# A change to a kernel

A Trainium2 kernel in Tile. Each change is traced through the code before it is run; then its result is given, and at the end why.

## The inputs

From the reference program:

~~~python
D_MODEL = 2048
BATCH = 1
SEQ = 512
DEPTH = 1
DEC_BATCH = 8
DEC_SEQ = 1
PAST_LEN = 2048
PAGE_SIZE = 128
N_HEADS = 8
N_KV_HEADS = 2
HEAD_DIM = 128
Q_PER_KV = N_HEADS // N_KV_HEADS
ATTN_WIDTH = N_HEADS * HEAD_DIM
KV_WIDTH = N_KV_HEADS * HEAD_DIM
IDX_HEADS = 16
IDX_DIM = 128
TOPK_MAX = 256
Q_BLOCK = 128
GMLP_WIDTH = 1024
GMLP_GROUPS = 8
GMLP_GROUP_DIM = GMLP_WIDTH // GMLP_GROUPS
CHUNK = 128
RMS_EPS = 1e-6
LN_EPS = 1e-5
SPLIT_SIZES = (ATTN_WIDTH, KV_WIDTH, KV_WIDTH, IDX_HEADS * IDX_DIM, IDX_HEADS, IDX_DIM, ATTN_WIDTH,
               GMLP_WIDTH, GMLP_WIDTH, GMLP_WIDTH, D_MODEL, D_MODEL)
IN_WIDTH = sum(SPLIT_SIZES)
kernel_name = "dsa_gmlp_gated_hybrid_step"
_first_inputs = setup_inputs
_narrow_inputs = setup_inputs
~~~

The reference program's inputs, by name, type and shape:

~~~text
x_prompt: float32 [1, 512, 2048]
x_sample: float32 [8, 1, 2048]
cache_k: float32 [1, 160, 128, 2, 128]
cache_v: float32 [1, 160, 128, 2, 128]
cache_k_idx: float32 [1, 160, 128, 128]
page_table: int32 [8, 16]
norm_in_g: float32 [1, 2048]
w_in: float32 [1, 2048, 11920]
w_proj_a: float32 [1, 1024, 2048]
w_proj_b: float32 [1, 1024, 2048]
w_out: float32 [1, 2048, 2048]
ln_g: float32 [1, 1024]
ln_b: float32 [1, 1024]
w_spatial: float32 [1, 8, 128, 128]
b_spatial: float32 [1, 8, 128]
norm_f_g: float32 [2048]
~~~

## The kernel

This version passes the check below. Parts that the changes do not touch are left out, as marked.

~~~python
from concourse import mybir
import concourse.bass as bass
import concourse.tile as tile
from concourse.masks import make_identity
from concourse._compat import with_exitstack
F32 = mybir.dt.float32
F32R = mybir.dt.float32r
I32 = mybir.dt.int32
U32 = mybir.dt.uint32
AF = mybir.ActivationFunctionType
ALU = mybir.AluOpType
AX = mybir.AxisListType
P = 128
D = 2048
NS = 8
S = 512
T = NS + S
HALF = T // 2
KT = D // P
# ... lines 20 to 28 left out
C_ZA, C_U, C_VB, C_ZB, C_GA, C_GB = 3728, 4752, 5776, 6800, 7824, 9872
SCALE = HD ** -0.5
WSCALE = (NIH ** -0.5) * (HD ** -0.5)
NEG = -1.0e30
GONE = -3.0e38
SLOTS = 37
STEPS = 16
LOOK = 2
SLOOK = 3
NQI = T - P
# ... lines 39 to 44 stand in the diff
DVE_SHARE = 0.95
DVE_MOST = 4000.0
def pos(c):
    return (c - 1) % NB
def off(c):
    return NS + P * pos(c)
@with_exitstack
def kernel_body(
    ctx, tc, x_prompt, x_sample, cache_k, cache_v, cache_k_idx, page_table, norm_in_g, w_in,
    w_proj_a, w_proj_b, w_out, ln_g, ln_b, w_spatial, b_spatial, norm_f_g,
    y_prompt, y_sample, new_k_p, new_v_p, new_ki_p, new_k_s, new_v_s, new_ki_s, new_gv_s,
):
    nc = tc.nc
    V = {"dve": 0.0, "credit": 0.0}
    class Counted:
        def __getattr__(self, name):
            f = getattr(nc.vector, name)
            def g(out, *a, **k):
# ... lines 63 to 68 left out
                elif name in ("max", "bn_stats", "tensor_reduce"):
                    src = k.get("in_", a[0] if a else None)
                    n = 1
                    for d in src.shape[1:]:
                        n *= d
                V["dve"] += (100 if name in ("max", "max_index", "match_replace") else 70) + n * (0.6 if name in ("tensor_scalar", "tensor_copy") else 1.042)
                return f(out, *a, **k)
            return g
    vec = Counted()
    const = ctx.enter_context(tc.tile_pool(name="const", bufs=1))
    hpool = ctx.enter_context(tc.tile_pool(name="hpool", bufs=1))
    wraw = ctx.enter_context(tc.tile_pool(name="wraw", bufs=3))
# ... lines 81 to 103 stand in the diff
    ys = y_sample.rearrange("b o d -> (b o) d")
    w_in2 = w_in[0]
    def TT(name, shape=(P, T), dt=F32):
        return pools["t"].tile(list(shape), dt, tag="t", name=name)
    def SB(name, shape=(P, 512)):
        return pss.tile(list(shape), F32, tag="s", name=name)
    def f32(ap):
        return ap.bitcast(F32)
    def mm3(out, ah, al, bh, bl, start, stop):
        nc.tensor.matmul(out, lhsT=ah, rhs=bh, start=start, stop=False)
        nc.tensor.matmul(out, lhsT=ah, rhs=bl, start=False, stop=False)
        nc.tensor.matmul(out, lhsT=al, rhs=bh, start=False, stop=stop)
    def sub(out, a, b):
        vec.tensor_tensor(out, a, b, op=ALU.subtract)
    def add(out, a, b):
        vec.tensor_tensor(out, a, b, op=ALU.add)
    def mul(out, a, b):
        vec.tensor_tensor(out, a, b, op=ALU.mult)
    def hilo(hi, lo, src):
        nc.scalar.activation(hi, src, AF.Copy)
        sub(lo, src, f32(hi))
    def halves(t):
        return t.rearrange("p (a n) -> p a n", a=2)
# ... lines 127 to 132 left out
    gT = const.tile([P, KT], F32, name="gT")
# ... lines 134 to 151 left out
    def group(ap, col, nk, rhs, evacs, cuts=((0, HALF, 0, 0), (HALF, T, 1, 0)), rows=False, at=(0, P), width=2 * P):
        groups.append((ap, col, nk, rhs, evacs, cuts, rows, at, width))
    hT_hi = hpool.tile([P, KT, T], F32R, name="hT_hi")
    hT_lo = hpool.tile([P, KT, T], F32R, name="hT_lo")
# ... lines 156 to 161 left out
    state = {"raw": 0, "ps": None}
    def sgroup(ap, col, forms, func, after):
        groups.append(dict(ap=ap, col=col, forms=forms, func=func, after=after))
    SEVEN = (1, 5, 7, 3, 2, 6, 4)
    def build():
        for g in groups:
            if isinstance(g, dict):
                r0 = len(raws)
                for kc in range(2):
                    raws.append((g["ap"], g["col"], kc, 2 * P))
                one = {}
                for step, f in enumerate(SEVEN):
                    chunks.append(dict(seven=True, rows=False, raw=r0, step=step, f=f, last=True, new=True, group=g, one=one, cuts=((0, HALF, 0, 0),)))
# ... lines 175 to 177 left out
            for kc in range(n):
                raws.append((ap, col, kc, width))
            if rows:
                for c in (None,) + ROWS:
                    for kq in range(2 * n):
                        chunks.append(dict(rows=True, raw=r0 + kq // 2, kq=kq, first=kq == 0, last=kq == 2 * n - 1,
                                           rhs=rhs, new=c is None, c=c, evac=evacs,
                                           cuts=((0, COLS_N, 0, 0),) if c is None else ((0, P, 0, 0),)))
                continue
            for u in range(2):
                for kc in range(n):
                    chunks.append(dict(
                        rows=False, raw=r0 + kc, u=u, c0=at[u], kc=kc, first=kc == 0, last=kc == n - 1, rhs=rhs,
                        cuts=cuts[u] if len(cuts) == 3 else cuts, new=True, evac=evacs[u]))
    def load_raw(halved=False):
        r = state["raw"]
# ... lines 194 to 196 left out
        t = wraw.tile([P, 8, 256], F32, name="raw")
        src = ap[kc * 1024:(kc + 1) * 1024, col:col + width].rearrange("(k p) c -> p k c", p=P)
        for c0, c1 in ((0, P), (P, width)) if halved else ((0, width),):
            nc.sync.dma_start(t[:, :, c0:c1], src[:, :, c0:c1])
        raw_tiles[r] = t
        state["raw"] = r + 1
    def split_steps(i, pieces):
        if i >= len(chunks) or not chunks[i]["new"]:
            return
        ch = chunks[i]
        hi = wspl.tile([P, 8, P], F32R, name="whi")
        lo = wspl.tile([P, 8, P], F32R, name="wlo")
        if ch.get("seven"):
            spl_tiles[ch["raw"], ch["step"]] = (hi, lo)
# ... lines 211 to 217 stand in the diff
            elif step == 3:
                add(b22, b11, b22)
                load_raw()
            elif step == 4:
                add(b21, b22, b21)
            elif step == 6:
                del raw_tiles[ch["raw"]], raw_tiles[ch["raw"] + 1]
                load_raw()
            return
        if ch["rows"]:
            hi, lo = (t.rearrange("p (k u) c -> p k (u c)", u=2) for t in (hi, lo))
            spl_tiles["rows", ch["kq"]] = (hi, lo)
            k0 = ch["kq"] % 2 * 4
            hilo(hi, lo, raw_tiles[ch["raw"]][:, k0:k0 + 4, :])
            if k0:
                del raw_tiles[ch["raw"]]
                load_raw()
            return
        src = raw_tiles[ch["raw"]][:, :, ch["c0"]:ch["c0"] + P]
        spl_tiles[ch["raw"], ch["u"]] = (hi, lo)
        n = 8 // pieces
        for k in range(0, 8, n):
            if ch["evac"] is packed:
                nc.scalar.activation(hi[:, k:k + n], src[:, k:k + n], AF.Copy)
                sub(hi[:, k:k + n, NIH:2 * NIH], src[:, k:k + n, :NIH], f32(hi[:, k:k + n, :NIH]))
            else:
                hilo(hi[:, k:k + n], lo[:, k:k + n], src[:, k:k + n])
            if k + n < 8:
                yield
# ... lines 247 to 254 stand in the diff
        c = ch["c"]
        if c is None and ch["first"]:
            state["ps"] = [pair_banks() for _ in range(2)]
        elif ch["first"]:
            state["ps"] = SB("rowp")
        for k in range(4):
            if k == 2:
                for job in state.pop("mid", ()):
                    next(job)
                    start(job)
            rh, rl = ch["rhs"](ch["kq"] * 4 + k)
            for u in range(2) if c is None else (0,):
                for j, (w, a) in enumerate(((hi, rh), (hi, rl), (lo, rh))):
                    flags = dict(start=ch["first"] and k == 0 and j == 0, stop=ch["last"] and k == 3 and j == 2)
                    if c is None:
                        nc.tensor.matmul(state["ps"][u][:, 0, :COLS_N], lhsT=w[:, k, u * P:(u + 1) * P],
                                         rhs=a[:, :COLS_N], **flags)
                    else:
                        nc.tensor.matmul(state["ps"][:, :2 * P], lhsT=a[:, off(c):off(c) + P], rhs=w[:, k, :], **flags)
        return state["ps"]
    def main_chunk(i, hook=None):
# ... lines 276 to 278 left out
        if ch.get("seven"):
            ps = one_bank()
            out = ps[:, :HALF]
            hi, lo = spl_tiles.pop((ch["raw"], ch["step"]))
            for k in range(8):
                rh, rl = ch["group"]["forms"](ch["f"], k)
                for j, (w, a) in enumerate(((hi, rh), (hi, rl), (lo, rh))):
# ... lines 286 to 288 left out
        if ch["first"]:
            state["ps"] = pair_banks()
        ps = state["ps"]
        hi, lo = spl_tiles.pop((ch["raw"], ch["u"]))
        for k in range(8):
            kt = ch["kc"] * 8 + k
            if hook is not None:
                hook(kt)
            rh, rl = ch["rhs"](kt)
            passes = ((hi, rh), (hi, rl), (lo, rh))[:2 if ch["evac"] is packed else 3]
# ... lines 299 to 304 left out
    def seven_after(ch, ps):
        g, one, step = ch["group"], ch["one"], ch["step"]
        out = ps[:, :HALF]
        if step == 0:
            one["s"], one["o"] = TT("s15"), [TT("c0"), TT("c1")]
        s, (o0, o1) = one["s"], one["o"]
        s1, s5 = s[:, :HALF], s[:, HALF:]
        if step == 0:
            nc.scalar.activation(s1, out, AF.Copy)
        elif step == 1:
            nc.scalar.activation(s5, out, AF.Copy)
        elif step == 2:
            add(o1[:, HALF:], out, s5)
            nc.scalar.activation(o0[:, HALF:], out, AF.Copy)
        elif step == 3:
            add(o1[:, :HALF], out, s5)
        elif step == 4:
            add(o0[:, :HALF], out, s1)
        elif step == 5:
            add(s1, out, s1)
            vec.scalar_tensor_tensor(halves(o1), halves(o1), -1.0, s1.unsqueeze(1).to_broadcast([P, 2, HALF]),
                                     op0=ALU.mult, op1=ALU.subtract)
            nc.scalar.activation(o1, o1, g["func"])
            add(o0[:, HALF:], o0[:, HALF:], s1)
        else:
            add(o0[:, HALF:], out, o0[:, HALF:])
            nc.scalar.activation(o0, o0, g["func"])
            for f, o in zip(g["after"], (o0, o1)):
                f(o)
    jobs, back = [], []
    def start(gen, first=False):
        jobs.insert(0, gen) if first else jobs.append(gen)
# ... lines 337 to 358 left out
    mixd = dram.tile([KT, P, T], F32, name="mixd")
    yd = dram.tile([KT, P, T], F32, name="yd")
    sigd = dram.tile([KT, P, T], F32, name="sigd")
    od = {x: dram.tile([8, P, T], F32, name="od" + x) for x in "ab"}
    oTd = dram.tile([8, P, S], F32, name="oTd")
    evacs_of = {}
    ob, oa = {}, {}
    def lz(name, *a):
        return lambda *b: evacs_of[name](*a)(*b)
    packed = lz("evac_wi")
    full = ((0, HALF, 0, 0), (HALF, T, 1, 0))
    for j in range(0, 16, 2):
        if j == WIKI_AT:
            group(w_in2, C_WI, KT, rhs_h, [packed, lz("evac_ki")], (((0, NQI, 0, 0),), full, None),
                  at=(0, NIH), width=NIH + HD)
        group(w_in2, C_QI + j * P, KT, rhs_h, [lz("evac_qi", j), lz("evac_qi", j + 1)], ((0, NQI, 0, 0),))
    for kind, col in (("k", C_K), ("v", C_V)):
        group(w_in2, col, KT, rhs_h, [lz("evac_kv", kind, 0), lz("evac_kv", kind, 1)])
    for j in range(0, 8, 2):
        group(w_in2, C_VB + j * P, KT, rhs_h, [lz("evac_vb", j), lz("evac_vb", j + 1)])
    for j4 in (0, 4):
        for j in (j4, j4 + 2):
            group(w_in2, C_U + j * P, KT, rhs_h, [lz("evac_u", j), lz("evac_u", j + 1)])
        for j in (j4, j4 + 2):
            group(w_in2, C_ZB + j * P, KT, rhs_h, [lz("evac_zb", j), lz("evac_zb", j + 1)])
    forms = {}
    def plain_gate():
        x, col, j = gates.pop(0)
        group(w_in2, col + j * P, KT, rhs_h, [lz("evac_gate", x, j), lz("evac_gate", x, j + 1)])
    forms = {}
    def plain_za(j):
        group(w_in2, C_ZA + j * P, KT, rhs_h, [lz("evac_za", j), lz("evac_za", j + 1)])
    def by_seven(col, func, after):
        sgroup(w_in2, col, lambda f, k: forms[f](k), func, after)
# ... lines 393 to 401 stand in the diff
        for j in range(0, 16, 2):
            by_seven(col + j * P, AF.Sigmoid, [lz("gated", x, j), lz("gated", x, j + 1)])
    for j in range(0, 16, 2):
        group(w_proj_a[0], j * P, 8, lambda k: oa[k], [lz("evac_ya", j), lz("evac_ya", j + 1)])
    for j in range(0, 16, 2):
        group(w_out[0], j * P, KT, rhs_h, [lz("out_cols", j), lz("out_rows", j)], rows=True)
    build()
    rows_first = [i for i, ch in enumerate(chunks) if ch["rows"]][0]
    first7 = [i for i, ch in enumerate(chunks) if ch.get("seven")][0]
    last7 = [i for i, ch in enumerate(chunks) if ch.get("seven")][-1]
    def quad(t, r, k, n=2):
        return t[:, (r % 2) * 8 + k:(r % 2) * 8 + k + n, (r // 2) * HALF:(r // 2 + 1) * HALF]
    def build_forms():
        A11, A12, A21, A22 = range(4)
        made, x6s = {}, []
        for f, r in ((1, A11), (2, A12), (4, A22), (6, A21)):
            forms[f] = lambda k, r=r: tuple(quad(t, r, k, 1)[:, 0, :] for t in (hT_hi, hT_lo))
        def T2(name, dt=F32):
            return TT(name, (P, 2, HALF), dt)
        def keep(f, k, x):
            made[f, k] = (T2("Fh", F32R), T2("Fl", F32R))
            hilo(*made[f, k], x)
        for f in (3, 5, 7):
            forms[f] = lambda k, f=f: tuple(t[:, k % 2, :] for t in made[f, k - k % 2])
        def parts(k):
# ... lines 427 to 461 stand in the diff
    nc.scalar.activation(sqw, ident[:1, :1], AF.Sqrt)
    p0_cm = tc.tile_pool(name="rows", bufs=1)
    p0 = p0_cm.__enter__()
    xw = {}
    xst = p0.tile([NS, D], F32, name="xst")
    nc.sync.dma_start(xst, xs)
    for c in (1, 2, 3):
        xw[c] = p0.tile([P, D], F32, name=f"xw{c}")
        for a in range(2):
            cols = slice(a * (D // 2), (a + 1) * (D // 2))
            nc.sync.dma_start(xw[c][:, cols], xp[c * P:(c + 1) * P, cols])
        if c == 1:
            g16 = const.tile([KT, P], F32, name="g16")
# ... lines 475 to 482 left out
    nc.tensor.transpose(g16T[:, :KT], g16, ident[:KT, :KT])
# ... lines 484 to 498 left out
        ps = SB("pgp")
# ... lines 500 to 516 left out
    def finish_stats(c, n, s=None):
        if s is None:
# ... lines 519 to 523 left out
    def h_cols(ps, c0, c1, k):
        nc.scalar.activation(hT_hi[:, k, c0:c1], ps, AF.Copy, scale=gT[:, k:k + 1])
        vec.scalar_tensor_tensor(hT_lo[:, k, c0:c1], ps, gT[:, k:k + 1], f32(hT_hi[:, k, c0:c1]),
                                 op0=ALU.mult, op1=ALU.subtract)
    def scale_rows(c, engines):
        r = rstd[:, c:c + 1]
        for q, engine in engines:
# ... lines 531 to 533 left out
            elif engine == "act":
                nc.scalar.activation(t, t, AF.Copy, scale=r)
# ... lines 536 to 543 left out
    psx = SB("xsT", (P, KT, NS))
    for k in range(KT):
# ... lines 546 to 552 left out
    nc.scalar.activation(gT, g16T[:, :KT], AF.Copy)
    squares(xw[3], P, 3, 0)
    squares(xw[3], P, 3, 1)
    xsg = const.tile([P, KT, NS], F32, name="xsg")
    mul(xsg, psx, gT.unsqueeze(2).to_broadcast([P, KT, NS]))
# ... lines 558 to 561 left out
    hilo(hT_hi[:, :, 0:NS], hT_lo[:, :, 0:NS], xsg)
    def h_tile(k):
        if k >= KT:
            return
        ps = SB("xT")
# ... lines 567 to 569 left out
    def first_block():
        x0 = [TT("x0", (P, 512)) for _ in range(4)]
# ... lines 572 to 584 left out
        for k0 in range(0, KT, 4):
# ... lines 586 to 591 left out
    def evac_wi():
        def f(ps):
            t = TT("wiT", (2 * NIH, NQI))
            nc.scalar.activation(t, ps[:2 * NIH, 0, :NQI], AF.Copy, scale=WSCALE)
            start(wi_rows(t))
# ... lines 597 to 607 left out
    def evac_ki():
        def f(ps):
            t = TT("kif", (P, T))
            nc.scalar.activation(halves(t), ps[:, :, :HALF], AF.Copy)
            kh, kl = TT("kiTh", (P, S), F32R), TT("kiTl", (P, S), F32R)
            hilo(kh[:, P:], kl[:, P:], t[:, off(1):off(0)])
            hilo(kh[:, :P], kl[:, :P], t[:, off(0):])
            V["kiT"] = (kh, kl)
            vec.tensor_copy(kiTs, t[:, :NS])
            start(ki_rows(t))
            start(indexer())
        return f
    def ki_rows(t):
# ... lines 621 to 625 left out
        nc.scalar.activation(r, pt.rearrange("p (c d) -> p c d", c=NB), AF.Copy)
# ... lines 627 to 634 left out
    def evac_qi(h):
        def f(ps):
            hi, lo = TT("qih", (P, NQI), F32R), TT("qil", (P, NQI), F32R)
            hilo(hi, lo, ps[:, 0, :NQI])
            nc.scalar.activation(qsi[:, :, h], ps[:, 0, :NS], AF.Copy)
            qix[h] = (hi, lo)
        return f
    acc = {}
    def indexer():
# ... lines 644 to 646 left out
        while i < len(order) or pend:
# ... lines 648 to 658 left out
            while len(pend) < 2 and i < len(order) and order[i][0] in qix:
# ... lines 660 to 663 left out
                lo = off(b)
                mm3(ps[:, :n], qh[:, lo:lo + P], ql[:, lo:lo + P],
                    V["kiT"][0][:, :n], V["kiT"][1][:, :n], True, True)
                pend.append((h, b, ps))
# ... lines 668 to 670 left out
        back.append(prompt_top())
    def prompt_top():
# ... lines 673 to 675 left out
        for _ in range(TOPP // 8):
# ... lines 677 to 684 left out
    pieces = [(b, q) for b in range(NS) for q in range(4)]
    def gather_kidx(i):
        if i >= len(pieces):
            return
        b, q = pieces[i]
        t = TT("kg", (P, 512))
        nc.gpsimd.indirect_dma_start(
            out=t, out_offset=None, in_=kidx_rows,
            in_offset=bass.IndirectOffsetOnAxis(ap=kidx_ix[:, b, q:q + 1], axis=0))
# ... lines 694 to 696 left out
    def sample_scores():
# ... lines 698 to 722 left out
        qr = [TT("qrep", (P, 4, NS, NIH), F32R) for _ in range(2)]
        hilo(qr[0], qr[1], pq)
# ... lines 725 to 733 left out
        while n < len(pieces) or queue or done:
# ... lines 735 to 743 left out
            if queue:
                l, parts = queue.pop(0)
                b, q = pieces[l]
                if q == 0:
                    sp = SB("ssp")
                for j in range(4):
                    for m, y in enumerate(parts[j // 2]):
                        nc.tensor.matmul(sp[:, q * P:(q + 2) * P], lhsT=qown[b][:, j, :], rhs=y[:, j % 2],
                                         start=j == 0 and m == 0, stop=j == 3 and m == 1)
                if q == 2:
                    done.append((b, sp))
                    del qown[b]
            if n < len(pieces):
                parts = []
                x = [kg.pop(l).rearrange("p (m j d) -> p m j d", m=4, j=4) for l in (n, n + 1)]
                for a in (0, 2):
# ... lines 760 to 763 left out
                    yh, yl = TT("kgh", (P, 2, 2 * P), F32R), TT("kgl", (P, 2, 2 * P), F32R)
                    nc.scalar.activation(yh, y, AF.Copy)
                    nc.gpsimd.tensor_tensor(yl, y, f32(yh), op=ALU.subtract)
                    parts.append((yh, yl))
                queue.append((n, parts))
                b, q = pieces[n]
# ... lines 770 to 779 left out
    def select_setup():
# ... lines 781 to 799 left out
        nc.scalar.activation(blk, M[:, 0, :], AF.Copy)
# ... lines 801 to 819 left out
        SEL.update(M=M, blk=blk, K=K, tab=tab)
    def sample_top():
        while not SEL:
# ... lines 823 to 862 left out
        vec.tensor_scalar(gt, x, thr, 0.0, op0=ALU.is_gt, op1=ALU.add, accum_out=cnt[:, 0:1])
        vec.tensor_scalar(eq, x, thr, 0.0, op0=ALU.is_equal, op1=ALU.add, accum_out=cnt[:, 1:2])
# ... lines 865 to 870 left out
        while n < P + 1:
# ... lines 872 to 878 left out
        sub(left, left, p[:, 3:4])
        vec.scalar_tensor_tensor(b, a, left, eq, op0=ALU.is_le, op1=ALU.mult)
# ... lines 881 to 902 left out
        at = small[:, 32:48].rearrange("p (a b) -> p a b", a=2)
# ... lines 904 to 910 left out
        for hh in range(2):
            for b_ in range(NS):
                nc.gpsimd.indirect_dma_start(
                    out=ridx[:, hh, b_:b_ + 1], out_offset=None, in_=ld,
                    in_offset=bass.IndirectOffsetOnAxis(ap=lidx[:, hh, b_:b_ + 1], axis=0))
# ... lines 916 to 919 left out
    def evac_kv(kind, j):
        def f(ps):
            t = TT("kvf", (P, T))
            nc.scalar.activation(halves(t), ps[:, :, :HALF], AF.Copy)
            if kind == "k":
                kf[j] = t
            start(kv_rows(kind, j, t))
        return f
    def kv_rows(kind, j, t):
# ... lines 929 to 934 left out
        out = (new_k_p if kind == "k" else new_v_p)[0, 0, :, j, :]
        nc.gpsimd.dma_start(out.rearrange("(c p) d -> p c d", p=P), r)
        if kind == "v":
# ... lines 938 to 941 left out
        vec.tensor_copy(kvs[kind][:, j, :], p2[:NS, :P])
        if j == 1:
            nc.gpsimd.dma_start((new_k_s if kind == "k" else new_v_s)[0, :, 0, :, :], kvs[kind])
            nc.gpsimd.dma_start(kd if kind == "k" else vd, kvs[kind].rearrange("p j d -> p (j d)"))
    G = {}
    def gmlp_setup():
        wr = []
        for a in range(2):
            t = TT("wsr", (P, 4, P))
            nc.gpsimd.dma_start(t, w_spatial[0, a * 4:(a + 1) * 4].rearrange("g t s -> t g s"))
            wr.append(t)
        G["lng"], G["lnb"], G["bs"] = [], [], []
        bflat = b_spatial[0].rearrange("g t -> (g t)")
        for a in range(2):
            for key, src in (("lng", ln_g[0]), ("lnb", ln_b[0]), ("bs", bflat)):
                t = TT(key, (P, 512))
                nc.gpsimd.dma_start(t, src[a * 512:(a + 1) * 512].partition_broadcast(P))
                G[key].append(t)
        yield
        pts = []
        for a in range(2):
# ... lines 963 to 965 left out
            pts.append(pt)
        yield
        G["wT"] = []
        for a in range(2):
            t = TT("wT", (P, 4, P))
            nc.scalar.activation(t, pts[a].rearrange("p (g t) -> p g t", g=4), AF.Copy)
            nc.gpsimd.affine_select(out=t, in_=t, compare_op=ALU.is_ge, fill=0.0, base=0,
                                    pattern=[[0, 4], [1, P]], channel_multiplier=-1)
            G["wT"].append(t)
# ... lines 975 to 989 left out
    def evac_vb(g):
        def f(ps):
            t = TT("vbf", (P, T))
            nc.scalar.activation(halves(t), ps[:, :, :HALF], AF.Gelu)
            start(vb_rows(g, t))
        return f
    def vb_rows(g, t):
# ... lines 997 to 1005 left out
        nc.scalar.activation(vr[g], pt.rearrange("p (c d) -> p c d", c=NB), AF.Copy)
# ... lines 1007 to 1011 left out
        if g == 7:
# ... lines 1013 to 1019 left out
            for a in range(2):
                vec.tensor_scalar(vsr[a], vsr[a], mv[:NS, 4, 0:1], lrs[:NS, 4:5],
                                        op0=ALU.subtract, op1=ALU.mult)
# ... lines 1023 to 1031 left out
            for k in range(8):
                for c in range(NB):
                    vec.tensor_scalar(vr[k][:, c, :], vr[k][:, c, :], mv[:, c, 0:1], lrs[:, c:c + 1],
                                            op0=ALU.subtract, op1=ALU.mult)
# ... lines 1036 to 1040 left out
    def evac_u(g):
        def f(ps):
            t = TT("uf", (P, T))
            nc.scalar.activation(halves(t), ps[:, :, :HALF], AF.Gelu)
            pre[g] = t
            start(mixing(g))
        return f
    def mixing(g):
        while G.get("vn", 0) <= g or "w00" not in G:
# ... lines 1050 to 1064 left out
    def evac_zb(g):
        def f(ps):
            t = TT("zf", (P, T))
            nc.scalar.activation(halves(t), ps[:, :, :HALF], AF.Silu)
            tz[g] = t
            start(gate_b(g))
        return f
    def gate_b(g):
        while ("pre", g) not in G:
            yield
        t = tz.pop(g)
        mul(t, t, pre.pop(g))
        nc.gpsimd.dma_start(od["b"][g], t)
    yl, sig, part = {}, {}, {}
    def load(to, n, src):
        if n < KT:
            to[n] = TT("ld")
            nc.gpsimd.dma_start(to[n], src[n])
    def evac_yb(d):
        def f(ps):
            t = TT("y")
            nc.scalar.activation(halves(t), ps[:, :, :HALF], AF.Copy)
            nc.gpsimd.dma_start(yd[d], t)
            if d == KT - 1:
                load(yl, 0, yd)
                load(yl, 1, yd)
        return f
    def gated(x, d):
        def f(t):
            if x == "a":
                nc.gpsimd.dma_start(sigd[d], t)
            else:
                start(times_branch(d, t))
        return f
    def times_branch(d, t):
        yield
        mul(t, t, yl.pop(d))
        load(yl, d + 2, yd)
        nc.gpsimd.dma_start(mixd[d], t)
    def load_o(x, o, k):
        lo = TT("ol", (P, T), F32R)
        nc.gpsimd.dma_start(f32(lo), od[x][k])
        o[k] = [None, lo]
    def split_o(o, k):
        lo = o[k][1]
# ... lines 1110 to 1126 stand in the diff
        yield
        for k in range(3):
            yield
            split_o(oa, k)
        while state["i"] < last7 - 5:
            yield
        for k in range(3, 8):
            load_o("a", oa, k)
        yield
        for n in range(2):
# ... lines 1137 to 1139 left out
        for k in (3, 4, 5):
            split_o(oa, k)
            yield
        split_o(oa, 6)
        split_o(oa, 7)
    def evac_ya(d):
        def f(ps):
            t, p = sig.pop(d), part.pop(d)
            mul(halves(t), ps[:, :, :HALF], halves(t))
            add(t, t, p)
            hilo(hT_hi[:, d, :], hT_lo[:, d, :], t)
            load(sig, d + 2, sigd)
            load(part, d + 2, mixd)
            if d == XR_AT:
                start(load_x())
# ... lines 1155 to 1157 left out
    def kv_split(kv):
        kh, kl = TT("kTh", (P, S), F32R), TT("kTl", (P, S), F32R)
        hilo(kh[:, :P], kl[:, :P], kf[kv][:, off(0):])
        hilo(kh[:, P:], kl[:, P:], kf[kv][:, off(1):off(0)])
        vh, vl = TT("vh", (P, NB, HD), F32R), TT("vl", (P, NB, HD), F32R)
        hilo(vh, vl, vrows[kv])
        kv_cur[kv] = (kh, kl, vh, vl)
    def evac_q(h):
        def f(ps):
            if h % 4 == 0:
                kv_split(h // 4)
            hi, lo = TT("qh", (P, T), F32R), TT("ql", (P, T), F32R)
            nc.scalar.activation(halves(hi), ps[:, :, :HALF], AF.Copy, scale=SCALE)
            vec.scalar_tensor_tensor(halves(lo), ps[:, :, :HALF], SCALE, f32(halves(hi)),
                                           op0=ALU.mult, op1=ALU.subtract)
            vec.tensor_scalar(qs[:, :, h], ps[:, 0, :NS], SCALE, None, op0=ALU.mult)
            V["q"] = h
# ... lines 1175 to 1182 stand in the diff
        sA, sB, sC = SB("sA"), SB("sB"), SB("sC")
        at = {3: sA[:, :512], 2: sB[:, :384], 1: sC[:, :256], 0: sB[:, 384:512]}
        for b in (3, 2, 1, 0):
            lo = off(b)
            n = P * (b + 1)
            mm3(at[b], qh[:, lo:lo + P], ql[:, lo:lo + P], kh[:, :n], kl[:, :n], True, True)
        yield
        pA, pB, pC = TT("pA", (P, 512)), TT("pB", (P, 512)), TT("pC", (P, 256))
        pr = {3: pA, 2: pB[:, :384], 1: pC, 0: pB[:, 384:512]}
        mx = const.tile([P, 4], F32, name="mx4", bufs=2)
        sm = const.tile([P, 4], F32, name="sm4", bufs=2)
# ... lines 1194 to 1212 left out
        for nm, t, n in (("A", tA, 512), ("B", tB, 512), ("C", tC, 256)):
            ph, pl = TT("pt" + nm + "h", (P, n), F32R), TT("pt" + nm + "l", (P, n), F32R)
            hilo(ph, pl, t[:, :n])
            sp.append((ph, pl))
# ... lines 1217 to 1219 left out
        mm3(o[:, 128:384], vh[:, 2, :], vl[:, 2, :], sp[2][0], sp[2][1], False, False)
        mm3(o[:, 256:384], vh[:, 3, :], vl[:, 3, :], sp[1][0][:, 384:], sp[1][1][:, 384:], False, True)
        yield
        t = TT("oT", (P, S))
        nc.scalar.activation(t, o, AF.Copy)
        nc.gpsimd.dma_start(oTd[h], t)
        V["o"] = h + 1
    def load_oT(h):
        if h < 8:
            oT[h] = TT("oTl", (P, S))
# ... lines 1230 to 1235 stand in the diff
        return f
    def gated_a(h):
        return lambda t: start(gate_a(h, t))
    def gate_a(h, t):
        while V.get("o", 0) <= h:
            yield
        if h == 0:
            load_oT(0)
            load_oT(1)
        vec.tensor_copy(zs[:, h, :], t[:, :NS])
        mul(t[:, NS:], t[:, NS:], oT.pop(h))
        load_oT(h + 2)
        nc.gpsimd.dma_start(od["a"][h, :, NS:], t[:, NS:])
        V["za"] = V.get("za", 0) + 1
    krows = cache_k[0].rearrange("n s k d -> (n s) (k d)")
    vrows_c = cache_v[0].rearrange("n s k d -> (n s) (k d)")
    def sample_attend():
        while "ridx" not in V:
# ... lines 1254 to 1256 left out
        def gather(kind, b):
            t = TT(kind + "g", (P, 2, 256))
            for hh in range(2):
                nc.gpsimd.indirect_dma_start(
                    out=t[:, hh, :], out_offset=None, in_=krows if kind == "k" else vrows_c,
                    in_offset=bass.IndirectOffsetOnAxis(ap=ridx[:, hh, b:b + 1], axis=0))
            got[kind, b] = t
            if b % 2 == 0:
                u = TT(kind + "n", (P, 2, 256))
                nc.gpsimd.dma_start(u, (kd if kind == "k" else vd)[b:b + 2].rearrange(
                    "b c -> (b c)").partition_broadcast(P))
                bc[kind, b] = u
        def fixed(kind, b):
            t = got.pop((kind, b))
            vec.copy_predicated(t[:, 1, :], newm[:, b:b + 1].to_broadcast([P, 256]), bc[kind, b - b % 2][:, b % 2, :])
# ... lines 1272 to 1274 left out
        while V.get("q") != 7:
            yield
        ql = [TT("qsl", (P, NS, 8), F32R) for _ in range(2)]
        hilo(ql[0], ql[1], qs)
        qd = [TT("qsd", (P, NS, 4, 2, 8), F32R) for _ in range(4)]
# ... lines 1280 to 1288 left out
        for i in range(0, NS + 4, 2):
            if full_ is not None:
# ... lines 1291 to 1300 left out
            for b, parts in ready:
                if b % 4 == 0:
                    sc = SB("ssP", (64, 4, P))
                for j in range(4):
                    for m, y in enumerate(parts):
                        nc.tensor.matmul(sc[:, b % 4, :], lhsT=qd[j][:, b].rearrange("p i l h -> p (i l h)"),
                                         rhs=y[:, j * P:(j + 1) * P], start=j == 0 and m == 0, stop=j == 3 and m == 1)
                if b % 4 == 3:
                    full_ = (b - 3, sc)
            for b in (i, i + 1):
                if b < NS:
# ... lines 1312 to 1319 stand in the diff
                    gather("k", b + 4)
                elif b < NS:
                    gather("v", b - 4)
            yield
        pt = SB("srP", (P, 2, 2, 2, 32))
        for a in range(2):
            for i in range(2):
                nc.tensor.transpose(pt[:64, a, :, i, :], scs[:, a, i].rearrange("r v b h -> r (v b h)"), ident[:64, :64])
        yield
# ... lines 1329 to 1332 left out
        vec.tensor_reduce(m, in_=pt, axis=AX.X, op=ALU.max)
# ... lines 1334 to 1342 left out
        hilo(ph.rearrange("p a v b h -> p (a v b h)"), pl.rearrange("p a v b h -> p (a v b h)"),
             p2.rearrange("p a n -> p (a n)"))
        own_p = []
        for b in range(NS):
# ... lines 1347 to 1351 left out
            own_p.append(t[:, b % 2].rearrange("p a l v b h -> p a (l v b h)"))
        po = SB("soP", (P, 256))
        ready = []
        for i in range(0, NS + 2, 2):
            for b, vh, vl in ready:
                for hh in range(2):
                    first, last = b == 0 and hh == 0, b == NS - 1 and hh == 1
                    for hi in (True, False) if first else (False, True):
                        n = P if hi else 64
                        nc.tensor.matmul(po[:n], lhsT=own_p[b][:, hh, :n], rhs=(vh if hi else vl)[:, hh, :],
                                         start=first and hi, stop=last and hi)
            ready = []
            for b in (i, i + 1):
                if b < NS:
                    t = fixed("v", b)
                    vh, vl = TT("vsh", (P, 2, 256), F32R), TT("vsl", (P, 2, 256), F32R)
                    hilo(vh, vl, t)
                    ready.append((b, vh, vl))
# ... lines 1370 to 1373 left out
        nc.scalar.activation(pos_, po, AF.Copy)
# ... lines 1375 to 1382 left out
        while V.get("za", 0) < 8:
# ... lines 1384 to 1389 left out
    def load_x():
# ... lines 1391 to 1394 left out
        for b in range(NS):
            nc.gpsimd.dma_start(xr["gs"][b * KT:(b + 1) * KT], norm_f_g.rearrange("(d j) -> d j", j=P))
        for q in range(4):
            if q == 2:
                while state["i"] < rows_first:
# ... lines 1400 to 1405 left out
    fss = const.tile([P, NB, KT // 2], F32, name="fss")
    sT = const.tile([P, NS, KT], F32, name="sT")
    own = const.tile([P, NS, KT], F32, name="own")
    nc.gpsimd.memset(own, 1.0)
    nc.gpsimd.affine_select(out=own, in_=own, compare_op=ALU.is_ge, fill=0.0, base=0,
                            pattern=[[-KT, NS], [0, KT]], channel_multiplier=1)
    nc.gpsimd.affine_select(out=own, in_=own, compare_op=ALU.is_ge, fill=0.0, base=KT - 1,
                            pattern=[[KT, NS], [0, KT]], channel_multiplier=-1)
    def out_cols(j):
        def f(ps):
            ts = []
            for u in range(2):
                t = TT("of", (P, COLS_N))
                nc.scalar.activation(t, ps[u][:, 0, :COLS_N], AF.Copy)
                vec.tensor_copy(sT[:, :, j + u], t[:, :NS])
                ts.append(t)
            if j == KT - 2:
                state["mid"] = [out_samples(), turned(j, ts)]
            else:
                start(turned(j, ts))
        return f
    def turned(j, ts):
# ... lines 1428 to 1431 left out
        if j < KT - 2:
            yield
        add_rows(j, (1, 2), [pt[:, i].rearrange("p u d -> p (u d)") for i in range(2)])
        if j == KT - 2:
            yield from finish((1, 2))
    def out_rows(j):
        def f(c, ps):
            add_rows(j, (c,), [ps[:, :2 * P]])
            if j == KT - 2:
                job = finish((c,))
                if c == ROWS[-1]:
                    for _ in job:
                        pass
                else:
                    start(job)
        return f
    def add_rows(j, cs, rows):
        junk6 = TT("junk6", (P, 2 * P))
        q, cols = j // 4, slice(j % 4 * P, (j % 4 + 2) * P)
        for c, r in zip(cs, rows):
# ... lines 1452 to 1454 left out
        for c in cs:
            x = xr[c, q][:, cols]
            (vec if j == KT - 2 else nc.gpsimd).tensor_tensor(x, x, xr["g", q][:, cols], op=ALU.mult)
    frs = const.tile([P, NB], F32, name="frs")
    fsum = const.tile([P, NB], F32, name="fsum")
    def finish(cs):
# ... lines 1461 to 1463 left out
        for i, (c, q) in enumerate([(c, q) for c in cs for q in range(4)]):
            x, r = xr[c, q], frs[:, pos(c):pos(c) + 1]
            engine = ("dve", "act", "dve", "act")[i % 4] if cs == ROWS[-1:] else FIN[i % 4]
            if engine == "act":
                nc.scalar.activation(x, x, AF.Copy, scale=r)
# ... lines 1469 to 1475 left out
    def out_samples():
        pt = SB("osp")
        nc.tensor.transpose(pt[:, :P], sT.rearrange("p b d -> p (b d)"), ident)
        x, jk = xr["xs"], TT("jks", (P, P))
        sq = const.tile([P, 3], F32, name="sq")
        add(x, x, pt[:, :P])
        nc.scalar.activation(jk, x, AF.Square, accum_out=sq[:, 0:1])
        yield
        p2 = SB("osq")
        nc.tensor.matmul(p2[:, 0:1], lhsT=own.rearrange("p b d -> p (b d)"), rhs=sq[:, 0:1], start=True, stop=True)
        yield
        rsqrt(sq[:, 1:2], sq[:, 2:3], p2[:, 0:1], 1.0 / D, 0)
        vec.scalar_tensor_tensor(x, x, sq[:, 1:2], xr["gs"], op0=ALU.mult, op1=ALU.mult)
        nc.sync.dma_start(ys.rearrange("b (d j) -> (b d) j", j=P), x)
    evacs_of.update(evac_wi=evac_wi, evac_ki=evac_ki, evac_qi=evac_qi, evac_kv=evac_kv, evac_vb=evac_vb, evac_u=evac_u, evac_zb=evac_zb, evac_yb=evac_yb, evac_ya=evac_ya, gated_a=gated_a, gated=gated, evac_q=evac_q, evac_za=evac_za, out_cols=out_cols, out_rows=out_rows)
    load_raw()
    split(0, 2)
    h_tile(0)
    h_tile(1)
    early = {}
    for i, k0 in ((1, 1), (2, 6), (3, 11)):
        steps = split_steps(i, 4)
        for k in range(4):
            early[k0 + k] = steps
    def hook(kt):
        next(early.get(kt, iter(())), 0)
        h_tile(kt + 2)
    pending = []
    def slot_ns(i):
        return 24 * sum((t1 - t0) / 2.4 + 2.8 for t0, t1, _, _ in chunks[i]["cuts"])
    ahead = 1 + LOOK
    for i in range(len(chunks)):
        state["i"] = i
        seven = chunks[i].get("seven")
        if not seven:
# ... lines 1511 to 1522 stand in the diff
            if seven:
                pending.append((seven_after, (ch, ps)))
            elif not ch["rows"]:
                pending.append((ch["evac"], (ps,)))
            elif ch["c"] is None:
                pending.append((ch["evac"][0], (ps,)))
            else:
                pending.append((ch["evac"][1], (ch["c"], ps)))
        if i == 1:
            p0_cm.__exit__(None, None, None)
            tpool = ctx.enter_context(tc.tile_pool(name="tpool", bufs=SLOTS))
            pools["t"] = tpool
            start(first_block())
# ... lines 1536 to 1549 stand in the diff
            if next(j, 0) == 0:
                jobs.remove(j)
        V["credit"] = min(V["credit"] + DVE_SHARE * slot_ns(i), DVE_MOST) - V["dve"]
        V["dve"] = 0.0
        while back and V["credit"] > 0:
            if next(back[0], 0) == 0:
                back.pop(0)
            V["credit"] -= V["dve"]
            V["dve"] = 0.0
    for f, a in pending:
        f(*a)
    while jobs:
# ... lines 1562 to 1568 stand in the diff
         (1, 8, 1, 2, 128), (1, 8, 1, 2, 128), (1, 8, 1, 128), (1, 8, 1, 1024)]
def kernel(**inputs):
    import numpy as _np
    import concourse.bacc as _bacc
    import concourse.tile as _tile
    from concourse import mybir as _mybir
    from concourse.bass_utils import run_bass_kernel_spmd as _run
    nc = _bacc.Bacc("TRN2", target_bir_lowering=False, num_devices=1)
    arrays, args = {}, []
    for name in _INS:
        a = _np.ascontiguousarray(inputs[name])
        arrays[f"in_{name}_dram"] = a
        args.append(nc.dram_tensor(f"in_{name}_dram", a.shape, _mybir.dt.from_np(a.dtype), kind="ExternalInput").ap())
    for i, shape in enumerate(_OUTS):
        args.append(nc.dram_tensor(f"out_{i}_dram", shape, _mybir.dt.float32, kind="ExternalOutput").ap())
# ... lines 1584 to 1587 left out
~~~

## The check

Each version is built for the chip and then run in the instruction-level simulator with its race detector on. The run must end, and the outputs must be finite and agree with the reference within bounds. A version can fail by a data race, a semaphore race, a deadlock, NaN or inf, wrong values, a read of memory that it has not written, or a refusal by the build. The simulator fills memory that was never written with NaN and refuses most reads of bytes that still belong to an earlier tile. Tile gives a tile its slot at its first write; tiles of one tag take their slots in the order in which the code first writes them, while other ready work may be reordered; a deadlock over slots is found when the kernel is built. The race detector takes semaphore waits and drains, with what follows from them, as order. Queue order serves between TensorE's matmuls and transposes, except in the row-tile case below; on another engine it does not order a compute instruction's write after an earlier compute instruction's read, whatever the distance. It also counts as data races, when nothing orders them, two engines on one PSUM bank and 32-partition quadrant, reads included; two matmuls from different row tiles of one tiling mode into one bank and quadrant; and two Pool instructions in which different Q7 cores both read or both write the same 16 partitions, the cores being counted from each operand's start partition. A wait on an engine's compute instruction covers its earlier compute instructions. Most reads of SBUF or PSUM bytes last written under another tensor's name are refused, padding included.

## Change 1, to the kernel above

~~~diff
--- before.py
+++ after.py
@@ -39,6 +39,7 @@
 WIKI_AT = 4
 SEL_AT = 40
 XR_AT = 10
+FORMS_AT = 11
 COLS_N = NS + 2 * P
 ROWS = (3, 0)
 FIN = ("dve", "act", "pool", "pool")
@@ -81,23 +82,17 @@
     wspl = ctx.enter_context(tc.tile_pool(name="wspl", bufs=4))
     pools = {}
     dram = ctx.enter_context(tc.tile_pool(name="scratch", bufs=1, space=bass.MemoryType.DRAM))
+    psm = ctx.enter_context(tc.tile_pool(name="psm", bufs=2, space=bass.MemoryType.PSUM))
     pss = ctx.enter_context(tc.tile_pool(name="pss", bufs=4, space=bass.MemoryType.PSUM))
     ctx.enter_context(tc.manual_schedule())
-    mains = {}
-    def banks(kind):
-        if mains.get("kind") == kind:
-            return
-        if "cm" in mains:
-            mains["cm"].__exit__(None, None, None)
-        mains["n"] = mains.get("n", 0) + 1
-        cm = tc.tile_pool(name=f"psm{mains['n']}", bufs=2 if kind == "pair" else 4, space=bass.MemoryType.PSUM)
-        mains.update(kind=kind, cm=cm, pool=cm.__enter__())
+    half = {}
     def pair_banks():
-        banks("pair")
-        return mains["pool"].tile([P, 2, 512], F32, name="pm")
+        return psm.tile([P, 2, 512], F32, name="pm")
     def one_bank():
-        banks("one")
-        return mains["pool"].tile([P, 512], F32, name="pone")
+        if "t" in half:
+            return half.pop("t")[:, 1, :]
+        half["t"] = pair_banks()
+        return half["t"][:, 0, :]
     xp = x_prompt[0]
     xs = x_sample.rearrange("b o d -> (b o) d")
     yp = y_prompt[0]
@@ -211,7 +206,10 @@
             a, b = raw_tiles[ch["raw"]], raw_tiles[ch["raw"] + 1]
             b11, b12, b21, b22 = a[:, :, :P], a[:, :, P:], b[:, :, :P], b[:, :, P:]
             step = ch["step"]
-            hilo(hi, lo, (b11, b11, b12, b22, b21, b22, b21)[step])
+            src = (b11, b11, b12, b22, b21, b22, b21)[step]
+            nc.scalar.activation(hi, src, AF.Copy)
+            yield
+            sub(lo, src, f32(hi))
             if step == 0:
                 add(b11, b11, b12)
                 add(b12, b12, b22)
@@ -247,8 +245,12 @@
         if ch["u"] == 1:
             del raw_tiles[ch["raw"]]
             load_raw()
-    def split(i, pieces=1):
-        for _ in split_steps(i, pieces):
+    def split(i, pieces=1, then=None):
+        steps = split_steps(i, pieces)
+        if then is not None:
+            next(steps, 0)
+            then()
+        for _ in steps:
             pass
     def rows_chunk(ch):
         hi, lo = spl_tiles["rows", ch["kq"]]
@@ -393,9 +395,9 @@
     for j in range(0, 8, 2):
         group(w_in2, C_Q + j * P, KT, rhs_h, [lz("evac_q", j), lz("evac_q", j + 1)])
     plain_za(0)
+    plain_za(2)
     for d in range(0, 16, 2):
         group(w_proj_b[0], d * P, 8, lambda k: ob[k], [lz("evac_yb", d), lz("evac_yb", d + 1)])
-    plain_za(2)
     for j in (4, 6):
         by_seven(C_ZA + j * P, AF.Silu, [lz("gated_a", j), lz("gated_a", j + 1)])
     for x, col in (("b", C_GB), ("a", C_GA)):
@@ -427,35 +429,28 @@
             return [(f32(quad(hT_hi, r, k)), f32(quad(hT_lo, r, k))) for r in range(4)]
         for k in range(0, 8, 2):
             (h11, l11), _, (h21, l21), (h22, l22) = parts(k)
-            x = T2("x5")
-            sub(x, h22, h21)
-            add(x, x, l22)
-            sub(x, x, l21)
-            keep(5, k, x)
-            yield
-            x = T2("x7")
-            sub(x, h11, h21)
-            add(x, x, l11)
-            sub(x, x, l21)
+            x, y, x5 = T2("x"), T2("x6"), T2("x5")
+            add(x, h21, l21)
+            add(y, h11, l11)
+            sub(x5, h22, x)
+            add(x5, x5, l22)
+            keep(5, k, x5)
+            yield
+            sub(x, y, x)
             keep(7, k, x)
-            yield
-        while state["i"] < first7 - 4:
-            yield
-        for k in range(0, 8, 2):
-            (h11, l11), (h12, l12), _, _ = parts(k)
-            h5, l5 = (f32(t) for t in made[5, k])
-            x6 = T2("x6")
-            vec.scalar_tensor_tensor(x6, h5, -1.0, h11, op0=ALU.mult, op1=ALU.subtract)
-            sub(x6, x6, l5)
-            sub(x6, x6, l11)
-            x6s.append(x6)
+            vec.scalar_tensor_tensor(y, x5, -1.0, y, op0=ALU.mult, op1=ALU.subtract)
+            x6s.append(y)
+            yield
+        while state["i"] < first7:
+            yield
+        for k, x6 in zip(range(0, 8, 2), x6s):
+            _, (h12, l12), _, _ = parts(k)
             x = T2("x3")
             vec.scalar_tensor_tensor(x, x6, -1.0, h12, op0=ALU.mult, op1=ALU.subtract)
             sub(x, x, l12)
             keep(3, k, x)
-            yield
-        while state["i"] < first7:
-            yield
+            if k % 4 == 2:
+                yield
         for k, x6 in zip(range(0, 8, 2), x6s):
             hilo(quad(hT_hi, A21, k), quad(hT_lo, A21, k), x6)
     sqw = const.tile([1, 1], F32, name="sqw")
@@ -1110,17 +1105,13 @@
         o[k][0] = TT("oh", (P, T), F32R)
         hilo(o[k][0], lo, f32(lo))
     def loads_for_yb():
-        for k in range(0, 8, 2):
-            if k:
-                yield
-            load_o("b", ob, k)
-            load_o("b", ob, k + 1)
-            if k:
-                split_o(ob, k - 2)
-                split_o(ob, k - 1)
-        yield
-        split_o(ob, 6)
-        split_o(ob, 7)
+        for n in range(6):
+            for k in (2 * n, 2 * n + 1):
+                if n < 4:
+                    load_o("b", ob, k)
+                if n > 1:
+                    split_o(ob, k - 4)
+            yield
     def loads_for_ya():
         for k in range(3):
             load_o("a", oa, k)
@@ -1175,8 +1166,6 @@
             start(attend(h, hi, lo), first=True)
             if h == 7:
                 start(sample_attend())
-            if h == 6:
-                start(loads_for_yb())
         return f
     def attend(h, qh, ql):
         kh, kl, vh, vl = kv_cur[h // 4]
@@ -1230,6 +1219,8 @@
             nc.gpsimd.dma_start(oT[h], oTd[h])
     def evac_za(h):
         def f(ps):
+            if h == 0:
+                start(loads_for_yb())
             t = TT("za", (P, T))
             nc.scalar.activation(halves(t), ps[:, :, :HALF], AF.Silu)
             start(gate_a(h, t))
@@ -1312,8 +1303,7 @@
                     t = TT("kTs", (P, 512))
                     quads(t, fixed("k", b).rearrange("p a n -> p (a n)"))
                     yh, yl = TT("kTh", (P, 512), F32R), TT("kTl", (P, 512), F32R)
-                    nc.scalar.activation(yh, t, AF.Copy)
-                    nc.gpsimd.tensor_tensor(yl, t, f32(yh), op=ALU.subtract)
+                    hilo(yh, yl, t)
                     cur.append((b, (yh, yl)))
             for b in (i, i + 1):
                 if b + 4 < NS:
@@ -1511,12 +1501,14 @@
             while i > 1 and ahead < i + LOOK:
                 ahead += 1
                 split(ahead)
-        for f, a in pending:
-            f(*a)
+        def follow():
+            for f, a in pending:
+                f(*a)
+            pending.clear()
         while seven and ahead < i + SLOOK:
             ahead += 1
-            split(ahead)
-        pending = []
+            split(ahead, then=follow if pending else None)
+        follow()
         ps = main_chunk(i, hook if i < 2 else None)
         ch = chunks[i]
         if ch["last"]:
@@ -1536,14 +1528,12 @@
             start(kidx_rows_of())
         if i == 58:
             start(gmlp_setup())
-        if i == first7 - 14:
+        if i == first7 - FORMS_AT:
             start(build_forms())
         if i == last7 - 13:
             start(loads_for_ya())
         if i == last7:
-            for f, a in pending:
-                f(*a)
-            pending = []
+            follow()
         if i == SEL_AT:
             start(select_setup())
         for j in list(jobs):
@@ -1562,7 +1552,6 @@
         for j in list(jobs):
             if next(j, 0) == 0:
                 jobs.remove(j)
-    mains["cm"].__exit__(None, None, None)
 _INS = ["x_prompt", "x_sample", "cache_k", "cache_v", "cache_k_idx", "page_table", "norm_in_g", "w_in",
         "w_proj_a", "w_proj_b", "w_out", "ln_g", "ln_b", "w_spatial", "b_spatial", "norm_f_g"]
 _OUTS = [(1, 512, 2048), (8, 1, 2048), (1, 1, 512, 2, 128), (1, 1, 512, 2, 128), (1, 1, 512, 128),
~~~

### Trace

1. Hunks in order.
 - `FORMS_AT = 11` is a new constant.
 - PSUM: the swapped `psm{n}` pools give way to one `psm` (2 slots of `[P, 2, 512]`). `one_bank` hands out half 0, then half 1 of a pair.
 - The seven-form split does ACT `hi`, `yield`, DVE `sub`. `split` gains `then`.
 - `plain_za(2)` moves ahead of the `w_proj_b` groups.
 - `build_forms` makes forms 5, 7 and x6 in one loop, all in tag `t`. Form 3 comes at `first7`.
 - `loads_for_yb` is rewritten and now starts in `evac_za` at `h == 0`.
 - The sample K split uses `hilo` (DVE instead of Pool).
 - The main loop uses `follow`. `build_forms` starts at `first7 - FORMS_AT`. The closing `__exit__` goes.

2. PSUM space: `psm` takes 2 x 2 = 4 banks and `pss` takes 4, which makes 8. Seven chunks: 2 groups for za and 16 for the gates, 18 x 7 = 126, an even number, so `half` ends empty. Trip 0 writes A half 0, trip 1 A half 1, trip 2 B half 0, trip 3 B half 1. Trip 4 takes A's slot. A's readers are the `seven_after` calls of trips 0 and 1, issued no later than trip 2's `follow()`. ACT reads half 0 while PE writes half 1, and these are different banks. Each half gets its own `first_mm`, and the Trainium skill's PSUM page makes the zero region one 2 KiB bank, so no neighbour loses its bits.

3. Does `then` lose or repeat work? `next(steps, 0)` issues ACT `hi`, `follow` empties `pending`, and the rest of the generator issues `sub(lo, src, f32(hi))` before `add(b11, b11, b12)`. `seven_after` touches no raw tile. On the first seven trip two splits run, and the second sees `pending` empty and passes None. If the chunk is not new, `next` returns 0 and `then()` still runs. `whi` holds chunks i to i+3, which is 4 slots of 4. The closing line is `pending.clear()`.

4. Is `ob` ready for its first chunk? Let z be the first za chunk. za 0/1 takes z..z+3 and za 2/3 takes z+4..z+7 (two K pieces times two u). The proj_b groups have nk = 8, so 2 chunks each, 8 groups: z+8..z+23. So `first7` = z+24.
 `evac_za(0)` is pended after z+1 and called in trip z+2. The jobs loop steps each job once per chunk, so n=0 at z+2, n=1 at z+3, n=2 at z+4 (splits 0, 1), n=3 at z+5 (2, 3), n=4 at z+6 (4, 5), n=5 at z+7 (6, 7). At z+8 every `ob[k][0]` exists, with no trip to spare. Python order holds.

5. `hilo(yh, yl, t)` has SBUF operands and an F32R output on DVE, the form used throughout. It is legal.

6. Arithmetic of the forms. Old x5 = h22 - h21 + l22 - l21; new x5 is the same sum with h21 + l21 grouped. x7 = (h11 + l11) - (h21 + l21), the same. x6 = -x5 - (h11 + l11), where the old code used h5 + l5 for x5. x3 = -x6 - h12 - l12, unchanged. Form 3 is needed at SEVEN position 3. The last `yield` loop runs two pairs at `first7` and two at `first7 + 1`, before trip `first7 + 3`. The A21 overwrite follows in `first7 + 2`'s job step. Form 6 is at position 5, later than that, and the plain forms 1, 2 and 4 use other quadrants. Values hold.

7. Does tag `t`, with `SLOTS = 37`, hold what is now live? List the tiles that cannot be released while proj_b runs.
 - `ob`: `load_o` takes one tile ("ol") and `split_o` one ("oh") for each of 8 k, 16 in all. Every proj_b chunk reads all eight k, so the last reader is the matmul of z+23.
 - `oT`: `gate_a(2)` and `gate_a(3)` now run early (za 2/3 evacuated by about z+8). Each ends in `load_oT(h + 2)`, whose DMA writes `oT[4]` and `oT[5]`. Their only reader is `gate_a(4)` and `gate_a(5)`, behind the seven-form za group after z+24. That is 2 tiles.
 - forms: started at z+24-11 = z+13, one step per chunk: k=0 at z+13/14, k=2 at z+15/16, k=4 at z+17/18, k=6 at z+19/20.

8. Run the form steps.
 After z+14: made 4, x6s 1. Total 16 + 2 + 5 = 23.
 After z+16: made 8, x6s 2. Total 28.
 After z+18: made 12, x6s 3. Total 33.
 At z+19: x, y and x5 are first written, giving 36. `keep(5, 6, x5)` then needs Fh (37) and Fl (38). x5 is read again by the later `scalar_tensor_tensor`, y becomes x6, and x is read at z+20, so none of the three can go.
 Fl is the 38th live tile against 37 slots, before counting any `TT("y")` of `evac_yb` or tiles of `sample_attend`, whose lines are partly left out.

9. Could an earlier release save it? Retirement of `ob` needs PE to finish z+23. Fl is written by DVE in `hilo`'s `sub`. The weight split for chunk z+22 is issued at z+20 and for z+23 at z+21 (`ahead < i + LOOK`), and its `wlo` is also a DVE `sub`, behind Fl on the same in-order queue. So DVE waits for PE's z+23, and PE's z+23 waits for a DVE instruction behind the wait. `oT[4]` and `made` are read only from z+24 on, further behind. That is a cycle.

10. Does the same count condemn the version before, meaning the count is wrong? There proj_b was z+4..z+19 and the forms ran z+10..z+17 with no x6 kept. At the last step `ob` 16 + made 16 + x7 temporary 1 + `oT[2]`, `oT[3]` 2 = 35, leaving 2 for `y` tiles. The x6 tiles waited for `while state["i"] < first7 - 4`, i.e. z+20, just after `ob` was freed. That count fits 37. The change removes that wait, adds four kept x6 tiles and runs them while proj_b still has chunks to go.

11. Weighing: PSUM halves, `follow`, `ob` timing and form values all close. The slot demand of 38 against `SLOTS = 37` at z+19 holds on every schedule, since first writes go in code order. It is met when the kernel is built. The forecast is a slot deadlock around `keep(5, k, x5)` for k = 6. The residual doubt is in job lines that are not printed.

Verdict before the run: it deadlocks (chance of passing: 12 in 100).

### Result

The version deadlocked.

~~~text
DeadlockException: Deadlock detected!
Tile raw_9708 (needed by I-9709, InstDMACopy from kernel.py::195) is waiting for a slot of tag 'raw' (without tag= or offset=, a tile's tag is its name) of pool 'wraw' (bufs=3); all of that tag's slots are held by raw_9310, raw_9446, raw_9577.
Tile Fh_9638 (needed by I-9640, InstActivation from kernel.py::118) is waiting for a slot of tag 't' of pool 'tpool' (bufs=37); all of that tag's slots are held by Fh_9235, Fh_9301, Fh_9376, Fh_9437, Fh_9507, Fh_9568, Fl_9236, Fl_9302, Fl_9377, Fl_9438, Fl_9508, Fl_9569, oTl_8670, oTl_8806, oh_8508, oh_8513, oh_8593, oh_8598, oh_8662, oh_8665, oh_8732, oh_8735, ol_8278, ol_8280, ol_8392, ol_8394, ol_8506, ol_8511, ol_8591, ol_8596, so8_9364, x5_9633, x6_9229, x6_9370, x6_9501, x6_9632, x_9631.
Tile pm_9713 (needed by I-9714, InstMatmult from kernel.py::303) is waiting for a slot of tag 'pm' (without tag= or offset=, a tile's tag is its name) of pool 'psm' (bufs=2); all of that tag's slots are held by pm_9582, pm_9649.
If the tiles on a line above must be live at the same time, raise bufs= for their tag or give some of them another tag.
  line 1573, in kernel: with _tile.TileContext(nc) as tc:
~~~

## Trying a fix

Steps 8 and 9 found it: Fh_9638 is the first tile of `keep(5, 6, x5)`. The 37 holders are 16 ob, 12 made, 4 x6, x, x5, 2 oTl and so8, which makes Fh itself the 38th. `FORMS_AT = 11` places this before the last ob reader's splits.

~~~diff
--- before.py
+++ after.py
@@ -40,5 +40,5 @@
 SEL_AT = 40
 XR_AT = 10
-FORMS_AT = 11
+FORMS_AT = 7
 COLS_N = NS + 2 * P
 ROWS = (3, 0)
~~~

The k = 6 step moves to z+23, after that trip's matmuls are issued; their splits came at z+21, so ob frees its slots without later DVE or ACT work. Before it the peak is 36, besides passing y tiles. Form 3 ends in `first7 + 2`, just before its chunk. With c0 and c1 first written at `first7 + 3`, the count is 36 before x6 goes. That tight total, and left-out job lines, are the risk. Chance of passing: 85 in 100.

The patched version passed the check.

The passing run bears out the later start. It prints no slot counts, and the counts of 36 rest partly on lines that are left out. It was not run on a chip. The patch cures the fault: the program now orders its slots without a cycle. It moves the start: the forms begin four trips later than in change 1, and form 3 ends one trip later, with none to spare. Making x6 after `ob` is read would be another place. No run tested the PSUM halves or `follow` alone.

## Why change 1 failed

The deciding rule is stated with the check: a tile takes its slot at its first write, in code order. Under `tc.manual_schedule()`, which this kernel enters, a write that waits for a slot stops its queue, so at least one tile that holds a slot of the tag must reach its last use without any work that lies behind that write.

Before the change, the separate x6 loop protected these lines: its wait ended only after the last proj_b trip.

On a chip. The build stops while the instructions are being ordered, so no program exists and nothing reaches a chip.

The trace in hindsight. Steps 7 to 9 decided it: what is live in tag `t`, and a release that lies behind the wait.

Step 8, "Fl is the 38th live tile", is a count before tiles of unprinted lines, as the step says. With so8_9364, from lines left out, in the slot that the count left free, the blocked tile is Fh_9638.

Step 9, "So DVE waits for PE's z+23": the stopped instruction is the ACT write I-9640. The ACT copies that empty pm_9582 and pm_9649 lie behind it, so the matmul I-9714 finds no `pm` slot and PE already stops at z+21. ACT's `hi` splits for z+22 and z+23 lie behind it as well.

The doubt over left-out job lines is settled: they added one tile, and the count already overflowed without it. Step 10's total of 35 for the earlier kernel recounts correctly, leaving out tiles of unprinted lines. The PSUM halves, `follow` and the form values were not run in the failing version; they ran in the patched version, which passed as a whole.

To carry over. When a change makes temporaries longer-lived or moves their making earlier in a shared-tag pool, add up every tile live at that trip against `bufs`. If they exceed it, check whether any of those tiles can be released without an instruction that lies behind the waiting write.
